# A change to a kernel

A Trainium2 kernel in Tile. Each change is traced through the code before it is run; then its result is given, and at the end why.

## The inputs

From the reference program:

~~~python
D_MODEL = 1024
BATCH = 1
SEQ = 4096
DEPTH = 1
CTX_LEN = 256
GRID_W = 64
D_HGRN = 512
HGRN_HEADS = 4
HGRN_HEAD_DIM = D_HGRN // HGRN_HEADS
HGRN_CHUNK = 64
D_CONV = 512
CONV_WIDTH = 31
D_MIX = D_HGRN + D_CONV
SPLITS = [D_HGRN, 2 * D_HGRN, 3 * D_HGRN, 4 * D_HGRN, 5 * D_HGRN,
          5 * D_HGRN + D_CONV, 5 * D_HGRN + 2 * D_CONV]
D_IN = 5 * D_HGRN + 3 * D_CONV
EPS = 1e-6
kernel_name = "hymba_hgrn2_conformer_dit_block"
_first_inputs = setup_inputs
_narrow_inputs = setup_inputs
_drawn_inputs = setup_inputs
def setup_inputs(seed: int = 0) -> dict:
    key = jax.random.key(seed)
    ks = jax.random.split(key, 20)
    nrm = jax.random.normal
    f32 = jnp.float32
    return {
        "x": nrm(ks[0], (BATCH, SEQ, D_MODEL), f32),
        "c": nrm(ks[1], (BATCH, D_MODEL), f32),
        "ctx": nrm(ks[2], (BATCH, CTX_LEN, D_MODEL), f32),
        "c_ctx": nrm(ks[3], (D_MODEL,), f32),
        "norm_g": 1.0 + 0.02 * nrm(ks[4], (DEPTH, D_MODEL), f32),
        "w_mod": 0.5 * D_MODEL ** -0.5 * nrm(ks[5], (DEPTH, D_MODEL, 3 * D_MODEL), f32),
        "b_mod": 0.02 * nrm(ks[6], (DEPTH, 3 * D_MODEL), f32),
        "w_in": D_MODEL ** -0.5 * nrm(ks[7], (DEPTH, D_MODEL, D_IN), f32),
        "lb_logits": 0.5 * nrm(ks[8], (DEPTH + 1, 2, D_HGRN), f32),
        "hgrn_norm_g": 1.0 + 0.02 * nrm(ks[9], (DEPTH, D_HGRN), f32),
        "conv_w": CONV_WIDTH ** -0.5 * nrm(ks[10], (DEPTH, CONV_WIDTH, D_CONV), f32),
        "conv_b": 0.02 * nrm(ks[11], (DEPTH, D_CONV), f32),
        "conv_ln_g": 1.0 + 0.02 * nrm(ks[12], (DEPTH, D_CONV), f32),
        "conv_ln_b": 0.02 * nrm(ks[13], (DEPTH, D_CONV), f32),
        "w_out": D_MIX ** -0.5 * nrm(ks[14], (DEPTH, D_MIX, D_MODEL), f32),
        "final_norm_g": 1.0 + 0.02 * nrm(ks[15], (D_MODEL,), f32),
    }
def setup_inputs(seed=0):
    import zlib
    import numpy as np
    out = dict(_first_inputs(seed))
    spreads = {}
    factors = {'ctx': 8.0,
     'c_ctx': 8.0,
     'norm_g': 8.0,
     'b_mod': 3.95,
     'hgrn_norm_g': 28.505,
     'conv_b': 24.531,
     'conv_ln_g': 40.192,
     'conv_ln_b': 39.072,
     'final_norm_g': 8.283}
    for name, (base, spread) in spreads.items():
        noise = np.random.default_rng([zlib.crc32(name.encode()), seed]).standard_normal(out[name].shape)
        drawn = base * np.exp(spread * noise) if base else spread * noise
        out[name] = __import__('jax').numpy.asarray(drawn.astype(out[name].dtype))
    for name, factor in factors.items():
        out[name] = (out[name] * factor).astype(out[name].dtype)
    return out
def setup_inputs(seed=0):
    out = dict(_narrow_inputs(seed))
    wider = {'hgrn_norm_g': 4.59, 'conv_ln_g': 4.67, 'conv_ln_b': 4.64, 'final_norm_g': 3.25}
    for name, times in wider.items():
        mean = out[name].mean()
        out[name] = (mean + times * (out[name] - mean)).astype(out[name].dtype)
    return out
def setup_inputs(seed=0):
    import zlib
    import numpy as np
    out = dict(_drawn_inputs(seed))
    spreads = {}
    factors = {}
    for name, (base, spread) in spreads.items():
        noise = np.random.default_rng([zlib.crc32(name.encode()), seed]).standard_normal(out[name].shape)
        drawn = base * np.exp(spread * noise) if base else spread * noise
        out[name] = __import__('jax').numpy.asarray(drawn.astype(out[name].dtype))
    for name, factor in factors.items():
        out[name] = (out[name] * factor).astype(out[name].dtype)
    return out
~~~

## The kernel

This version passes the check below. Parts that the changes do not touch are left out, as marked.

~~~python
from contextlib import ExitStack
import concourse.bass as bass
from concourse import mybir
from concourse._compat import with_exitstack
from concourse.masks import make_identity
F16 = mybir.dt.float16
BF16 = mybir.dt.bfloat16
F32 = mybir.dt.float32
F32R = mybir.dt.float32r
I32 = mybir.dt.int32
U8 = mybir.dt.uint8
AF = mybir.ActivationFunctionType
ALU = mybir.AluOpType
AX = mybir.AxisListType
PSUM = bass.MemoryType.PSUM
DRAM = bass.MemoryType.DRAM
P = 128
D = 1024
KC = D // P
T = 4096
TB = 256
NB = T // TB
CTX = 256
NH = 4
GW = 64
TAPS = 31
HALF = TAPS // 2
H = P // 2
EPS = 1e-6
# ... lines 30 to 33 left out
R_NG, R_BM, R_LB, R_HG, R_CB, R_LG, R_LBI = 0, 8, 32, 48, 52, 56, 60
NROW = 64
def merge(*gens):
    runs = []
    for n, g in gens:
        runs.append([0, n, g])
    while runs:
        r = min(runs, key=lambda r: r[0] / r[1])
        try:
            next(r[2])
            r[0] += 1
        except StopIteration:
            runs.remove(r)
def chain(*gs):
    for g in gs:
        yield from g
# ... lines 50 to 53 left out
def idle(n):
    for _ in range(n):
        yield
def rsqrt(nc, pool, out, v, n, tag, eng=None):
    eng = eng or nc.gpsimd
    y, t, h = out, pool.tile([P, n], F32, tag=tag + "t", name=tag + "t"), v
    nc.vector.tensor_scalar(y.bitcast(I32), v.bitcast(I32), -0.5, float(0x5F3759DF), ALU.mult, ALU.add)
    if n == 1:
        h = pool.tile([P, n], F32, tag=tag + "h", name=tag + "h")
        eng.tensor_scalar(h, v, -0.5, 0.0, ALU.mult, ALU.add)
    for _ in range(3):
        if n == 1:
            eng.tensor_scalar(t, y, y, h, ALU.mult, ALU.mult)
            eng.tensor_scalar(y, t, 1.5, y, ALU.add, ALU.mult)
        else:
            eng.tensor_tensor(t, y, y, ALU.mult)
            eng.tensor_tensor(t, t, v, ALU.mult)
            eng.tensor_scalar(t, t, -0.5, 1.5, ALU.mult, ALU.add)
            eng.tensor_tensor(y, y, t, ALU.mult)
# ... lines 73 to 78 left out
):
    nc = tc.nc
    x, cx, out = x[0], cx[0], out[0]
    w_mod, w_in, w_out, conv_w = w_mod[0], w_in[0], w_out[0], conv_w[0]
    cp = ctx.enter_context(tc.tile_pool(name="cp", bufs=1))
    sm = ctx.enter_context(tc.tile_pool(name="sm", bufs=2))
    dr = ctx.enter_context(tc.tile_pool(name="dr", bufs=1, space=DRAM))
    ps_pr = ctx.enter_context(tc.tile_pool(name="ps_pr", bufs=2, space=PSUM))
    ps_tr = ctx.enter_context(tc.tile_pool(name="ps_tr", bufs=2, space=PSUM))
    ps_lv = ctx.enter_context(tc.tile_pool(name="ps_lv", bufs=2, space=PSUM))
# ... lines 89 to 91 left out
    ident = const([P, P], name="ident")
    make_identity(nc, ident)
    ones = const([P, P], name="ones")
    nc.vector.memset(ones, 1.0)
    vec = const([P, NROW], name="vec")
# ... lines 97 to 99 left out
    lbv = const([P, 2, NH], name="lbv")
    oml = const([P, 2, NH], name="oml")
    gv = const([P, 2, KC], name="gv")
    shv = const([P, 2, KC], name="shv")
    ra = const([P, 2], name="ra")
    es = const([P, 2, 8], name="es")
    aTd = [dr.tile([P, 2, KC, TB], F16, tag=f"aTd{b}", name=f"aTd{b}") for b in range(NB)]
    opd = [dr.tile([P, NH * P], F32, tag=f"opd{g}", name=f"opd{g}") for g in range(T // P)]
    qbd = [dr.tile([P, NH * P], F32, tag=f"qbd{g}", name=f"qbd{g}") for g in range(T // P)]
    ubd = [dr.tile([P, NH * P], F32, tag=f"ubd{g}", name=f"ubd{g}") for g in range(T // P)]
# ... lines 110 to 115 stand in the diff
        e = sm.tile([P, 2], F32, tag="expo", name="expo")[:, 0 : ssq.shape[1]]
        nc.vector.tensor_scalar(e, ssq, 2.0 ** -80, None, ALU.max)
        ei = e.bitcast(I32)
        nc.vector.tensor_scalar(ei, ei, 24, 23, ALU.logical_shift_right, ALU.logical_shift_left)
        nc.vector.tensor_scalar(out_r, e, 2.0 ** 64, None, ALU.mult)
        nc.vector.reciprocal(out_s, out_r)
        nc.vector.tensor_scalar(out_s, out_s, 2.0 ** 14, None, ALU.mult)
    sc2 = const([P, KC, 2], name="sc2")
    rwall = const([P, 8, 2], name="rwall")
    def group_scale(ssq, g):
        with tc.high_priority():
            tot = sm.tile([P, 1], F32, tag="tot", name="tot")
            nc.vector.tensor_reduce(tot, ssq, AX.X, ALU.add)
            pb = ps_lv.tile([P, 512], F32, tag="lv", name="pb")
            nc.tensor.matmul(pb[:, 0:1], ones, tot, start=True, stop=True)
            rw = rwall[:, g, :]
            tot2 = sm.tile([P, 1], F32, tag="tot2", name="tot2")
# ... lines 133 to 137 left out
    def split_chunk(hi, lo, st, g, dve=False):
        rw = rwall[:, g, 0:1]
        if dve:
            nc.vector.tensor_scalar(hi, st, rw, None, ALU.mult)
        else:
            nc.scalar.activation(hi, st, AF.Copy, scale=rw)
        nc.vector.scalar_tensor_tensor(lo, st, rw, hi, ALU.mult, ALU.subtract)
    def win_rows(g, k, n):
        return w_in[k * P : (k + n) * P, 512 * g : 512 * g + 512].rearrange("(k p) n -> p k n", p=P)
    wp = ctx.enter_context(tc.tile_pool(name="wp", bufs=1))
    e1 = ctx.enter_context(tc.tile_pool(name="e1", bufs=1))
    with ExitStack() as s1:
        W = {g: wp.tile([P, 2, KC, 512], F16, tag=f"w{g}", name=f"w{g}") for g in (G_ZF, G_V, G_U, G_UG)}
        pair = wp.tile([P, 2, 2, KC, 512], F16, tag="pair", name="pair")
        W[G_ZB], W[G_Q] = pair[:, 0], pair[:, 1]
        m1 = s1.enter_context(tc.tile_pool(name="m1", bufs=1))
        marks = {"sig": []}
        def after(ins):
            return tc.issue_after(ins.ins)
# ... lines 157 to 167 stand in the diff
            nc.vector.tensor_scalar(ssq, ssq, 1.0 / D, EPS, ALU.mult, ALU.add)
            rsqrt(nc, sm, r, ssq, 2, "xr")
            for i in range(2):
                nc.vector.tensor_scalar(xt[i], xt[i], r[:, i : i + 1], None, ALU.mult)
            yield
            for hf in range(2):
                if spread and hf:
                    A = e1.tile([P, 4, TB], F32, tag="f", name="A2", bufs=2)
                else:
                    A = e1.tile([P, 4, TB], F32, tag="A", name="A")
                for k2 in range(2):
                    if spread and hf:
                        ps = ps_o.tile([P, 2, TB], F32, tag="o", name="ps_x")
                    else:
                        ps = ps_tr.tile([P, 2, TB], F32, tag="tr", name="ps_x")
                    for kk in range(2):
                        k = hf * 4 + k2 * 2 + kk
                        for i in range(2):
                            nc.tensor.transpose(ps[:, kk, i * P : (i + 1) * P], xt[i][:, k * P : (k + 1) * P], ident)
                    for kk in range(2):
                        k = hf * 4 + k2 * 2 + kk
                        nc.scalar.activation(A[:, k2 * 2 + kk, :], ps[:, kk, :], AF.Identity,
                                             scale=gv[:, which, k : k + 1], bias=shv[:, which, k : k + 1])
                    yield
                sl = slice(hf * 4, hf * 4 + 4)
                nc.vector.tensor_copy(aT[:, 0, sl, :], A)
# ... lines 194 to 199 stand in the diff
            for j in range(2):
                n = 0
                for wi, ai in PASSES:
                    for k in range(KC):
                        nc.tensor.matmul(ps[:, j, :], w[:, wi, k, (ct + j) * P : (ct + j + 1) * P], aT[:, ai, k, :],
# ... lines 205 to 208 left out
        def proj_v(which, aT, vt, i):
            pv = ps_pr.tile([P, 512], F32, tag="pr", name="pv")
            n = 0
            for wi, ai in PASSES:
                for k in range(KC):
                    nc.tensor.matmul(pv, aT[:, ai, k, i * P : (i + 1) * P], W[G_V][:, wi, k, :], start=n == 0, stop=n == 23)
# ... lines 215 to 217 left out
            nc.scalar.activation(vt, pv, AF.Copy, scale=es[:, which, G_V : G_V + 1])
            yield
        def proj_f(which, aT, fts):
            for d, g in ((0, G_ZF), (1, G_ZB)):
                for ct in (0, 2):
                    ps = ps_pr.tile([P, 2, TB], F32, tag="pr", name="ps_z")
                    yield from proj_cm(ps, W[g], aT, ct)
                    for gi in range(2):
                        ins = nc.scalar.activation(fts[gi][:, d, ct : ct + 2, :], ps[:, :, gi * P : (gi + 1) * P],
                                                   AF.Sigmoid, scale=es[:, which, g : g + 1])
                    if which:
                        marks["sig"].append(ins)
                    for gi in range(2):
                        for j in range(2):
                            fa = fts[gi][:, d, ct + j, :]
                            nc.vector.tensor_scalar(fa, fa, oml[:, d, ct + j : ct + j + 1], lbv[:, d, ct + j : ct + j + 1],
                                                    ALU.mult, ALU.add)
                    yield
        masks = m1.tile([P, len(LEVELS), H], U8, name="masks")
        s_f = m1.tile([P, NH, P], F32, name="s_f")
        S = 512
        def raw(g):
            return W[g].rearrange("p a k n -> p (a k n)").bitcast(F32).rearrange("p (k n) -> p k n", n=512)
        def new_X():
# ... lines 242 to 248 stand in the diff
        def load_w(g, parts, k=0):
            for t in parts:
                n = t.shape[1]
                nc.sync.dma_start(t, win_rows(g, k, n))
                k += n
        def halves(t, n=4):
            return [t[:, i : i + n, :] for i in range(0, t.shape[1], n)]
        def scale_w(g, parts):
            ssq = sm.tile([P, 8], F32, tag="ssq", name="ssq")
            k = 0
            for i, t in enumerate(parts):
                n = t.shape[1]
                nc.scalar.activation(W[g].bitcast(BF16)[:, 0, k : k + n, :], t, AF.Square, accum_out=ssq[:, i : i + 1])
                k += n
            group_scale(ssq[:, 0 : len(parts)], g)
# ... lines 264 to 270 left out
        rows = m1.tile([NROW, P], F32, tag="sg", name="rows")
        cols = m1.tile([16, P], F32, tag="KT", name="cols")
        cwr = m1.tile([TAPS, 512], F32, tag="yr", name="cwr")
        for r0, src in ((R_C, c[0]), (R_CC, c_ctx)):
            nc.sync.dma_start(cols[r0 : r0 + 8, :], src.rearrange("(r p) -> r p", p=P))
        MOD = (2, 3, 0, 1)
        mod_st = {2: halves(raw(G_UG)), 3: halves(raw(G_U)), 0: halves(raw(G_Q)), 1: [new_X(), new_X()]}
        def load_mod(j, n):
            for i in range(0, KC, n):
# ... lines 280 to 282 left out
        for r0, src in ((R_NG, norm_g[0]), (R_BM, b_mod[0]), (R_LB, lb_logits.rearrange("a b n -> (a b n)")),
                        (R_HG, hgrn_norm_g[0]), (R_CB, conv_b[0]), (R_LG, conv_ln_g[0]), (R_LBI, conv_ln_b[0])):
# ... lines 285 to 296 left out
        pv1 = ps_lv.tile([P, 512], F32, tag="lv", name="pv1")
# ... lines 298 to 303 left out
        pv0 = ps_lv.tile([P, 512], F32, tag="lv", name="pv0")
# ... lines 305 to 310 left out
        pc0 = ps_lv.tile([P, 512], F32, tag="lv", name="pc0")
# ... lines 312 to 326 left out
                pt = ps_lv.tile([P, 512], F32, tag="lv", name="pt")
# ... lines 328 to 331 left out
        tmp8 = const([P, 2, KC], name="tmp8")
        tmps = const([P, 2, KC], name="tmps")
# ... lines 334 to 336 left out
        with tc.high_priority():
            for i in range(2):
                nc.vector.tensor_tensor(shv[:, i, :], mcol[:, 0:8, i], vec[:, R_BM : R_BM + 8], ALU.add)
                nc.vector.tensor_tensor(gv[:, i, :], mcol[:, 8:16, i], vec[:, R_BM + 8 : R_BM + 16], ALU.add)
                nc.vector.scalar_tensor_tensor(gv[:, i, :], gv[:, i, :], 1.0, vec[:, R_NG : R_NG + 8], ALU.add, ALU.mult)
            nc.vector.tensor_tensor(tmp8, gv, gv, ALU.mult)
            nc.vector.tensor_tensor(tmps, shv, shv, ALU.mult)
            nc.vector.scalar_tensor_tensor(tmp8, tmp8, 1024.0, tmps, ALU.mult, ALU.add)
            nc.vector.tensor_scalar(tmp8, tmp8, 2.0, None, ALU.mult)
            nc.vector.tensor_reduce(bnd, tmp8, AX.X, ALU.add)
            pb0 = ps_lv.tile([P, 512], F32, tag="lv", name="pb0")
# ... lines 348 to 350 left out
            for i in (1, 0):
                nc.vector.tensor_scalar(gv[:, i, :], gv[:, i, :], ta[:, i : i + 1], None, ALU.mult)
                nc.vector.tensor_scalar(shv[:, i, :], shv[:, i, :], ta[:, i : i + 1], None, ALU.mult)
        evac_scale(G_ZF)
        with tc.high_priority():
            for _ in prep_ctx:
                pass
        load_w(G_ZB, raws[G_ZB])
        scale_w(G_ZB, raws[G_ZB])
        evac_scale(G_ZB)
# ... lines 361 to 366 stand in the diff
        load_w(G_V, raws[G_V])
        it = e1.tile([P, H], I32, tag="q", name="it", bufs=2)
        ip = e1.tile([P, H], I32, tag="q", name="ip", bufs=2)
        nc.gpsimd.iota(it, pattern=[[1, H]], base=0, channel_multiplier=0)
        nc.gpsimd.iota(ip, pattern=[[0, H]], base=0, channel_multiplier=1)
        nc.vector.tensor_scalar(ip, ip, H - 1, None, ALU.bitwise_and)
        nc.vector.tensor_tensor(it, it, ip, ALU.bitwise_xor)
        for li, h in enumerate(LEVELS):
            nc.vector.tensor_scalar(ip, it, li, None, ALU.logical_shift_right)
            nc.vector.tensor_scalar(masks[:, li, :], ip, 1, None, ALU.is_equal)
        def later_weights():
            for g in (G_V, G_Q, G_UG, G_U):
                if g != G_V:
                    raws[g] = halves(new_X(), 2) + halves(new_X(), 2) if g == G_Q else small_tiles()
                    load_w(g, raws[g])
                i = {G_V: 0, G_Q: 1, G_UG: 2, G_U: 3}[g]
                if i:
                    with after(marks["sig"][i - 1]):
                        scale_w(g, raws[g])
                else:
                    scale_w(g, raws[g])
                evac_scale(g)
                yield from split_w(g, raws[g])
        N_LW = 4 + 4 + 8 + 8
        def new_f(gi):
            return e1.tile([P, 2, NH, P], F32, tag="f", name="f", bufs=2)
        def new_v():
            return m1.tile([P, NH, P], F32, tag="v", name="v", bufs=2)
        def double_f(ft, FL, h):
# ... lines 396 to 399 left out
            else:
                a = fap(FL, flo(h), [[508, 2], [2, n]])
                b = fap(FL, flo(h) + 1, [[508, 2], [2, n]])
            nc.vector.tensor_tensor(fap(FL, flo(2 * h), [[508, 2], [1, n]]), a, b, ALU.mult)
        def flo(h):
            return {2: 0, 4: 256, 8: 384, 16: 448, 32: 480, 64: 496, 128: 504}[h]
        def half(ft, FL, h, b):
# ... lines 407 to 409 left out
            return fap(FL, flo(h) + b, [[508, 2], [2, n], [0, h]])
        def xhalf(X, h, b, i0, step, cnt):
            n = S // (2 * h)
            dims = [[step, cnt], [2 * h, n]] + ([[1, h]] if h > 1 else [])
            return fap(X, i0 * S + b * h, dims)
        def keys_to_u(X, vt, d):
            pk = ps_tr.tile([P, NH, P], F32, tag="tr", name="pk")
            for hd in range(NH):
                nc.tensor.transpose(pk[:, hd, :], X[:, 3 * d, hd * P : (hd + 1) * P], ident)
            KT = m1.tile([P, NH, P], F32, tag="KT", name="KT", bufs=1)
# ... lines 420 to 427 left out
        def new_FL():
            return m1.tile([P, 2, 508], F32, tag="FL", name="FL", bufs=2)
# ... lines 430 to 439 left out
        def context_states(fc, vc):
            Xs, FLs = [], []
            for gi in range(2):
                X = new_X()
                nc.vector.tensor_scalar(fap(X, 0, [[3 * S, 2], [1, S]]), fc[gi].rearrange("p d h t -> p d (h t)"), -1.0, 1.0, ALU.mult, ALU.add)
                Xs.append(X)
                FLs.append(new_FL())
            h = 1
            while h < P:
                for gi in range(2):
                    X, FL = Xs[gi], FLs[gi]
                    for d in range(2):
                        n = S // (2 * h)
                        xa = xhalf(X, h, d, 3 * d, S, 1)
                        if h == 1:
                            fa = fap(fc[gi], d * S + (1 - d), [[0, 1], [2, n]])
                        else:
                            fa = fap(FL, d * 508 + flo(h) + (1 - d), [[0, 1], [2, n], [0, h]])
                        nc.vector.tensor_tensor(xa, xa, fa, ALU.mult)
                    double_f(fc[gi], FL, h)
                yield
                h *= 2
            f0, f1 = FLs[0][:, :, 504:508], FLs[1][:, :, 504:508]
            nc.vector.tensor_copy(s_f, keys_to_u(Xs[0], vc[0], 0))
            yield
            nc.vector.tensor_copy(s_b, keys_to_u(Xs[1], vc[1], 1))
            yield
            update(s_f, f1[:, 0, :], keys_to_u(Xs[1], vc[1], 0))
            yield
            update(s_b, f0[:, 1, :], keys_to_u(Xs[0], vc[0], 1))
            yield
        N_CST = 11
        def project_fq(aT, d):
            d["f"] = [new_f(0), new_f(1)]
            yield from proj_f(0, aT, d["f"])
            d["q"] = [e1.tile([P, NH, P], F32, tag="q", name="q", bufs=2) for _ in range(2)]
            for ct in (0, 2):
                ps = ps_pr.tile([P, 2, TB], F32, tag="pr", name="ps_q")
                yield from proj_cm(ps, W[G_Q], aT, ct)
                for gi in range(2):
                    nc.scalar.activation(d["q"][gi][:, ct : ct + 2, :], ps[:, :, gi * P : (gi + 1) * P], AF.Copy, scale=es[:, 0, G_Q : G_Q + 1])
                yield
        N_FQ = 12
# ... lines 483 to 507 left out
        def row_conv(b, d):
# ... lines 509 to 515 left out
            for j in range(TAPS):
# ... lines 517 to 519 left out
                lo, hi = max(0, -dl), min(GW, GW - dl)
# ... lines 521 to 527 left out
        N_CONV = 2 * TAPS
        def hgrn(b, d):
            fts, Xs, FLs = d["f"], [new_X(), new_X()], [new_FL(), new_FL()]
            SD = m1.tile([P, 2, NH, H], F32, tag="SD", name="SD", bufs=1)
            def scores(keys, queries):
                pl = ps_lv.tile([P, 2, NH, H], F32, tag="lv", name="pl")
# ... lines 534 to 539 left out
            for gi in range(2):
                X, q = Xs[gi], d["q"][gi]
# ... lines 542 to 546 left out
                kap = m1.tile([P, NH, P], F32, tag="km", name="kap", bufs=3)
                nc.vector.tensor_tensor(kap.rearrange("p h t -> p (h t)"), X[:, 0, :], X[:, 3, :], ALU.add)
                kaps.append(kap)
                if gi == 1:
                    pl = scores(kaps, lambda gi, hd, t0: d["q"][gi][:, hd, t0 : t0 + H])
                    nc.scalar.copy(SD, pl)
                yield
            for li, h in enumerate(LEVELS):
                n = S // (2 * h)
                kms = []
                for gi in range(2):
                    km = m1.tile([P, NH, P], F32, tag="km", name="km", bufs=3)
                    kd = [[2 * h, n], [h, 2]] + ([[1, h]] if h > 1 else [])
                    ks = [[2 * h, n], [3 * S + h, 2]] + ([[1, h]] if h > 1 else [])
                    nc.scalar.copy(fap(km, 0, kd), fap(Xs[gi], 0, ks))
                    kms.append(km)
                qs = [[2 * h, H // (2 * h)], [S + h, 2]] + ([[1, h]] if h > 1 else [])
                pl = scores(kms, lambda gi, hd, t0: fap(Xs[gi], S + hd * P + t0, qs))
                for gi in range(2):
                    f, X, FL = fts[gi], Xs[gi], FLs[gi]
                    xa, xb = xhalf(X, h, 0, 0, S, 2), xhalf(X, h, 1, 2, S, 2)
                    nc.vector.tensor_tensor(xa, xa, half(f, FL, h, 1), ALU.mult)
                    nc.vector.tensor_tensor(xb, xb, half(f, FL, h, 0), ALU.mult)
                    double_f(f, FL, h)
                    if gi == 1:
                        nc.vector.copy_predicated(SD, fap(masks, li * H, [[0, 2 * NH], [1, H]]), pl)
                    yield
            h = H
            pl = ps_lv.tile([P, 2, NH, H], F32, tag="lv", name="pl")
            for gi in range(2):
                for hd in range(NH):
# ... lines 578 to 591 stand in the diff
                double_f(f, FL, h)
                nc.sync.dma_start(qbd[g], X[:, 1, :])
# ... lines 594 to 600 stand in the diff
                for hd in range(NH):
                    nc.tensor.matmul(po[:, hd, :], SC[:, hd, :], v[:, hd, :], start=True, stop=False)
                    nc.tensor.matmul(po[:, hd, :], X[:, 2, hd * P : (hd + 1) * P], s_f[:, hd, :], start=False, stop=True)
                update(s_f, FL[:, 0, 504:508], pu)
                osb = m1.tile([P, NH, P], F32, tag="ub", name="osb", bufs=2)
                nc.scalar.copy(osb, po)
                nc.sync.dma_start(opd[g], osb.rearrange("p h t -> p (h t)"))
                yield
                pu = keys_to_u(X, v, 1)
                ub = m1.tile([P, NH, P], F32, tag="ub", name="ub", bufs=2)
                nc.scalar.copy(ub, pu)
                nc.sync.dma_start(ubd[g], ub.rearrange("p h t -> p (h t)"))
                yield
        N_HGRN = 22
# ... lines 615 to 628 stand in the diff
                pg = ps_o.tile([P, 512], F32, tag="o", name="pg")
                nc.tensor.matmul(pg, ones, acc[:, sl], start=True, stop=True)
                nc.vector.tensor_tensor(bt[:, sl], bt[:, sl], pg, ALU.add)
            nc.sync.dma_start(gtd, bt)
            yield
# ... lines 634 to 650 stand in the diff
            split_chunk(hl[:, 0, :], hl[:, 1, :], t, g)
# ... lines 652 to 667 stand in the diff
            for i, y in ((0, hi), (1, lo)):
                for n in range(2):
                    nc.sync.dma_start(wod[i][n][:, k, :], y[:, 512 * n : 512 * n + 512].bitcast(F32))
            yield
        side = {1: [gate_rows()], 2: [scale_w2(G_GA), scale_w2(G_GB)]}
        for i in range(4):
            side[3 + i] = [split_w2(G_GA, i), split_w2(G_GB, i)]
            side[7 + i] = [split_wo(2 * i), split_wo(2 * i + 1)]
        W2, late = {}, {}
        def load_w2():
            def gate_w(g, old):
                W2[g] = wp.tile([P, 2, KC, 512], F16, tag=f"w{old}", name=f"w2_{g}")
                for i in range(4):
                    nc.sync.dma_start(W2[g][:, :, 2 * i : 2 * i + 2, :].rearrange("p a k n -> p a (k n)"), w2d[g][i])
            def columns(b):
                nc.sync.dma_start(late["gu"][:, :, b * TB : (b + 1) * TB], gud[b])
# ... lines 684 to 693 left out
            for n, old in ((0, G_U), (1, G_V)):
                W2[0, n] = wp.tile([P, KC, 512], F32R, tag=f"w{old}", name=f"wo0{n}")
                nc.gpsimd.dma_start(W2[0, n], wod[0][n])
                yield
        N_W2 = 9
        blk = [{} for _ in range(NB)]
        aTs = {0: aT0}
        cur = {}
# ... lines 702 to 708 stand in the diff
                nc.sync.dma_start(aTd[b], aTs[b])
            else:
                late["gu"] = wp.tile([P, 2, T], F32, tag="pair", name="gu_all")
                late["yc"] = e1.tile([P, 2, 4, TB], F32, tag="aT", name="ycs", bufs=2)
            gens = [(N_HGRN, hgrn(b, d)), (N_CONV * 5 // 4, chain(idle(N_CONV // 4), row_conv(b, d)))]
            proj = [project_uv(b, aTs[b], d)]
            n_proj = N_UV
            if b + 1 < NB:
                proj.append(project_fq(aTs[b + 1], blk[b + 1]))
                n_proj += N_FQ
            else:
                n_proj *= 2
            gens.append((n_proj, chain(*proj)))
            if b in side:
# ... lines 723 to 729 stand in the diff
    with ExitStack() as s2:
# ... lines 731 to 737 stand in the diff
        def gates(b, d):
            aT = d["aT"]
            d["ga"] = e1.tile([P, 2, 512], F32, tag="f", name="ga", bufs=2)
            for i in (1, 0):
                ps = ps_pr.tile([P, 512], F32, tag="pr", name="ps_ga")
                n = 0
                for wi, ai in PASSES:
                    for k in range(KC):
                        nc.tensor.matmul(ps, aT[:, ai, k, i * P : (i + 1) * P], Wa[:, wi, k, :], start=n == 0, stop=n == 23)
# ... lines 747 to 749 left out
                nc.scalar.activation(d["ga"][:, i, :], ps, AF.Silu, scale=es[:, 0, G_GA : G_GA + 1])
            d["gb"] = []
            for ct in (0, 2):
                ps = ps_pr.tile([P, 2, TB], F32, tag="pr", name="ps_gb")
                for j in range(2):
                    n = 0
                    for wi, ai in PASSES:
                        for k in range(KC):
                            nc.tensor.matmul(ps[:, j, :], Wb[:, wi, k, (ct + j) * P : (ct + j + 1) * P], aT[:, ai, k, :],
# ... lines 759 to 762 left out
                if b % 2:
                    gb = e1.tile([P, 2, TB], F32, tag="q", name="gb", bufs=2)
                else:
                    gb = e1.tile([P, 2, TB], F32, tag=f"gu{2 - ct // 2}", name="gb")
                nc.scalar.activation(gb, ps, AF.Silu, scale=es[:, 0, G_GB : G_GB + 1])
                d["gb"].append(gb)
        N_GATE = 14
        def col_conv(b, d):
# ... lines 771 to 774 left out
            r0 = b * TB // GW
            nr = TB // GW
            for i in range(2):
                nc.vector.tensor_scalar(yc[:, 2 + i, :], gu_all[:, i, b * TB : (b + 1) * TB], convw[:, 2 + i, HALF : HALF + 1],
                                        vec[:, R_CB + 2 + i : R_CB + 3 + i], ALU.mult, ALU.add)
            yield
            for j in range(TAPS):
                dl = j - HALF
                lo, hi = max(r0, -dl), min(r0 + nr, GW - dl)
                if dl == 0:
                    continue
                for i in range(2):
                    if lo < hi:
                        ya = yc[:, 2 + i, (lo - r0) * GW : (hi - r0) * GW]
                        nc.vector.scalar_tensor_tensor(ya, gu_all[:, i, (lo + dl) * GW : (hi + dl) * GW], convw[:, 2 + i, j : j + 1],
                                                       ya, ALU.mult, ALU.add)
                    yield
        N_COL = 2 * TAPS - 1
        def load_group2(g, d):
            op = ops[:, g % 2]
            nc.sync.dma_start(op.rearrange("p h t -> p (h t)"), opd[g])
            qb = m2.tile([P, NH, P], F32, tag="qb", name="qb", bufs=1)
            nc.sync.dma_start(qb.rearrange("p h t -> p (h t)"), qbd[g])
            ub = m2.tile([P, NH, P], F32, tag="ub", name="ub", bufs=1)
            nc.sync.dma_start(ub.rearrange("p h t -> p (h t)"), ubd[g])
            d[g] = (op, ub, qb)
        def group_in(g, d):
            gi = g % 2
# ... lines 803 to 809 stand in the diff
                nc.tensor.matmul(pi[:, hd, :], qb[:, hd, :], s_b[:, hd, :], start=True, stop=True)
            nc.vector.tensor_tensor(op, pi, op, ALU.add)
            for hd in range(NH):
                nc.vector.scalar_tensor_tensor(s_b[:, hd, :], s_b[:, hd, :], fb_all[:, g, hd : hd + 1], ub[:, hd, :], ALU.mult, ALU.add)
            yield
            ps = ps_tr.tile([P, 512], F32, tag="tr", name="ps_c")
            for j in range(4):
                nc.tensor.transpose(ps[:, j * P : (j + 1) * P], yc[:, j, tk], ident)
            bs = sm.tile([P, 6], F32, tag="bs", name="bs")
            ba = sm.tile([P, 2], F32, tag="ba", name="ba")
            nc.vector.bn_stats(bs, ps)
            nc.vector.bn_aggr(ba, bs)
            nc.vector.tensor_scalar(ba[:, 1:2], ba[:, 1:2], EPS, None, ALU.add)
            r = sm.tile([P, 1], F32, tag="lnr", name="lnr")
            rsqrt(nc, sm, r, ba[:, 1:2], 1, "lnr")
            nm = sm.tile([P, 1], F32, tag="lnm", name="lnm")
            nc.gpsimd.tensor_tensor(nm, ba[:, 0:1], r, ALU.mult)
            nc.gpsimd.tensor_scalar(nm, nm, -1.0, 0.0, ALU.mult, ALU.add)
            yn = e1.tile([P, NH, P], F32, tag="gu0", name="yn")
# ... lines 829 to 835 stand in the diff
            ro = sm.tile([P, NH], F32, tag="or", name="or")
            rsqrt(nc, sm, ro, sq, NH, "or")
            yield
            ps = ps_tr.tile([P, NH, P], F32, tag="tr", name="ps_d")
            for j in range(4):
                nc.tensor.transpose(ps[:, j, :], yn[:, j, :], ident)
            for j in range(4):
                nc.scalar.activation(yn[:, j, :], ps[:, j, :], AF.Silu, scale=vec[:, R_LG + j : R_LG + j + 1],
                                     bias=vec[:, R_LBI + j : R_LBI + j + 1])
            yield
            for hd in range(NH):
                nc.scalar.activation(op[:, hd, :], op[:, hd, :], AF.Copy, scale=ro[:, hd : hd + 1])
            nc.vector.tensor_tensor(op, op, d["ga"][:, gi, :].rearrange("p (h t) -> p h t", t=P), ALU.mult)
# ... lines 849 to 851 left out
            yh = m2.tile([P, 2, NH, P], F32R, tag="yh", name="yh", bufs=2)
            yl = m2.tile([P, 2, NH, P], F32R, tag="yl", name="yl", bufs=2)
            nc.scalar.copy(yh[:, 1], yn)
            nc.vector.tensor_tensor(yl[:, 1], yn, yh[:, 1].bitcast(F32), ALU.subtract)
            yield
            ps = ps_tr.tile([P, NH, P], F32, tag="tr", name="ps_o")
            for hd in range(NH):
                nc.tensor.transpose(ps[:, hd, :], op[:, hd, :], ident)
            nc.scalar.copy(yh[:, 0], ps)
            nc.vector.tensor_tensor(yl[:, 0], ps, yh[:, 0].bitcast(F32), ALU.subtract)
            d["y", g] = (yh, yl, xt)
            yield
        N_IN = 7
        def group_out(g, d):
            yh, yl, h = d["y", g]
            hs = sm.tile([P, 2], F32, tag="hs", name="hs")
            for nh in range(2):
                sl = slice(nh * 512, nh * 512 + 512)
                py = ps_o.tile([P, 512], F32, tag="o", name="py")
                n = 0
                for y, wi in ((yh, 0), (yh, 1), (yl, 0)):
                    for k in range(KC):
                        nc.tensor.matmul(py, y[:, k // 4, k % 4, :], W2[wi, nh][:, k, :], start=n == 0, stop=n == 23)
                        n += 1
# ... lines 876 to 882 stand in the diff
            nc.vector.tensor_tensor(hv, hs[:, 0:1], hs[:, 1:2], ALU.add)
            nc.vector.tensor_scalar(hv, hv, 1.0 / D, EPS, ALU.mult, ALU.add)
            rsqrt(nc, sm, r, hv, 1, "hr")
            nc.vector.scalar_tensor_tensor(h, h, r, fng, ALU.mult, ALU.mult)
            nc.sync.dma_start(out[g * P : (g + 1) * P, :], h)
# ... lines 888 to 890 left out
        ds[NB - 1]["aT"] = aTs[NB - 1]
        merge((N_COL, col_conv(NB - 1, ds[NB - 1])), (N_GATE, gates(NB - 1, ds[NB - 1])))
        fng = e1.tile([P, D], F32, tag="A", name="fng")
        fg1 = final_norm_g.rearrange("(o n) -> o n", o=1)
        nc.sync.dma_start(fng, bass.AP(fg1.tensor, fg1.offset, [[0, P], [1, D]]))
        load_group2(NG - 1, ds[NB - 1])
        for n in range(2):
            W2[1, n] = m2.tile([P, KC, 512], F32R, tag=f"wo1{n}", name=f"wo1{n}")
            for k in range(0, KC, 4):
                nc.gpsimd.dma_start(W2[1, n][:, k : k + 4, :], wod[1][n][:, k : k + 4, :])
        pend = None
        for g in range(NG, -1, -1):
            gens = []
            if g < NG:
                gens.append((N_OUT, group_out(g, ds[g // 2])))
            if g > 0:
                if g > 1:
                    load_group2(g - 2, ds[(g - 2) // 2])
                gens.append((N_IN, group_in(g - 1, ds[(g - 1) // 2])))
# ... lines 910 to 922 left out
def kernel(**inputs):
# ... lines 924 to 930 left out
    for name in _INS:
        a = _np.ascontiguousarray(inputs[name])
        arrays[f"in_{name}_dram"] = a
        args.append(nc.dram_tensor(f"in_{name}_dram", a.shape, _mybir.dt.from_np(a.dtype), kind="ExternalInput").ap())
    for i, (shape, dtype) in enumerate(_OUTS):
        dt = _mybir.dt.from_np(_np.dtype(dtype))
        args.append(nc.dram_tensor(f"out_{i}_dram", shape, dt, kind="ExternalOutput").ap())
# ... lines 938 to 942 left out
~~~

## The check

Each version is built for the chip and then run in the instruction-level simulator with its race detector on. The run must end, and the outputs must be finite and agree with the reference within bounds. A version can fail by a data race, a semaphore race, a deadlock, NaN or inf, wrong values, a read of memory that it has not written, or a refusal by the build. The simulator fills memory that was never written with NaN and refuses most reads of bytes that still belong to an earlier tile. Tile gives a tile its slot at its first write; tiles of one tag take their slots in the order in which the code first writes them, while other ready work may be reordered; a deadlock over slots is found when the kernel is built. The race detector takes semaphore waits and drains, with what follows from them, as order. Queue order serves between TensorE's matmuls and transposes, except in the row-tile case below; on another engine it does not order a compute instruction's write after an earlier compute instruction's read, whatever the distance. It also counts as data races, when nothing orders them, two engines on one PSUM bank and 32-partition quadrant, reads included; two matmuls from different row tiles of one tiling mode into one bank and quadrant; and two Pool instructions in which different Q7 cores both read or both write the same 16 partitions, the cores being counted from each operand's start partition. A wait on an engine's compute instruction covers its earlier compute instructions. Most reads of SBUF or PSUM bytes last written under another tensor's name are refused, padding included.

## Change 1, to the kernel above

~~~diff
--- before.py
+++ after.py
@@ -110,6 +110,7 @@
     yrd = [dr.tile([P, 2, TB], F32, tag=f"yrd{b}", name=f"yrd{b}") for b in range(NB)]
     gud = [dr.tile([P, 2, TB], F32, tag=f"gud{b}", name=f"gud{b}") for b in range(NB)]
     gtd = dr.tile([P, D], F32, tag="gtd", name="gtd")
+    gsd = dr.tile([2, D], F32, tag="gsd", name="gsd")
     w2d = {g: [dr.tile([P, 2, 2 * 512], F16, tag=f"w2d{g}_{i}", name=f"w2d{g}_{i}") for i in range(4)] for g in (G_GA, G_GB)}
     wod = [[dr.tile([P, KC, 512], F32, tag=f"wod{i}_{n}", name=f"wod{i}_{n}") for n in range(2)] for i in range(2)]
     def exponent(out_s, out_r, ssq):
@@ -157,11 +158,11 @@
         def prep(src, r0, which, aT, spread=False):
             xt, ssq = [], sm.tile([P, 2], F32, tag="xssq", name="xssq")
             for i in range(2):
-                t = e1.tile([P, D], F32, tag="xt", name="xt", bufs=3)
+                t = e1.tile([P, D], F32, tag="xt", name="xt", bufs=2)
                 nc.sync.dma_start(t, src[r0 + i * P : r0 + (i + 1) * P, :])
                 xt.append(t)
             for i in range(2):
-                junk = e1.tile([P, D], BF16, tag="junk", name="junk")
+                junk = e1.tile([P, D], BF16, tag="A", name="junk")
                 nc.scalar.activation(junk, xt[i], AF.Square, accum_out=ssq[:, i : i + 1])
             yield
             r = sm.tile([P, 2], F32, tag="xr", name="xr")
@@ -194,6 +195,31 @@
                 marks["aT"] = nc.vector.tensor_tensor(aT[:, 1, sl, :], A, aT[:, 0, sl, :], ALU.subtract)
                 yield
         N_PREP = 8
+        def prep_rows(r0, aT):
+            xt, ssq = [], sm.tile([P, 2], F32, tag="xssq", name="xssq")
+            for i in range(2):
+                t = e1.tile([P, D], F32, tag="xt", name="xt", bufs=2)
+                nc.sync.dma_start(t, x[r0 + i * P : r0 + (i + 1) * P, :])
+                xt.append(t)
+            for i in range(2):
+                junk = e1.tile([P, D], BF16, tag="A", name="junk")
+                nc.scalar.activation(junk, xt[i], AF.Square, accum_out=ssq[:, i : i + 1])
+            yield
+            r = sm.tile([P, 2], F32, tag="xr", name="xr")
+            nc.vector.tensor_scalar(ssq, ssq, 1.0 / D, EPS, ALU.mult, ALU.add)
+            rsqrt(nc, sm, r, ssq, 2, "xr")
+            yield
+            for i in range(2):
+                nc.vector.scalar_tensor_tensor(xt[i], xt[i], r[:, i : i + 1], gs[:, 0, :], ALU.mult, ALU.mult)
+                nc.vector.tensor_tensor(xt[i], xt[i], gs[:, 1, :], ALU.add)
+                yield
+                hl = e1.tile([P, 2, D], F16, tag="A", name="hl")
+                nc.scalar.copy(hl[:, 0, :], xt[i])
+                nc.vector.tensor_tensor(hl[:, 1, :], xt[i], hl[:, 0, :], ALU.subtract)
+                for j in range(2):
+                    nc.sync.dma_start_transpose(aT[:, j, :, i * P : (i + 1) * P], hl[:, j, :])
+                yield
+        N_ROWS = 6
         def new_aT():
             return e1.tile([P, 2, KC, TB], F16, tag="aT", name="aT", bufs=2)
         def proj_cm(ps, w, aT, ct):
@@ -242,7 +268,7 @@
             return m1.tile([P, 4, S], F32, tag="X", name="X", bufs=2)
         def small_tiles():
             res = []
-            for pool, tag, n, bufs in ((m1, "km", 3, 3), (e1, "gu0", 1, 1), (e1, "gu1", 1, 1), (e1, "gu2", 1, 1), (m1, "SC", 2, 2)):
+            for pool, tag, n, bufs in ((m1, "km", 3, 3), (e1, "gu0", 1, 1), (e1, "gu1", 1, 1), (e1, "gu2", 1, 1), (m1, "SC", 1, 1), (m1, "SD", 1, 1)):
                 for _ in range(n):
                     res.append(pool.tile([P, 1, 512], F32, tag=tag, name="raw", bufs=bufs))
             return res
@@ -361,6 +387,14 @@
         with after(marks["aT"]):
             for _ in split_w(G_ZB, raws[G_ZB]):
                 pass
+        gs = m1.tile([P, 2, D], F32, name="gs")
+        pgs = ps_lv.tile([P, 512], F32, tag="lv", name="pgs")
+        gsr = m1.tile([KC, 2, P], F32, tag="KT", name="gsr")
+        for i, t in enumerate((gv, shv)):
+            nc.tensor.transpose(pgs[0:KC, i * P : (i + 1) * P], t[:, 0, :], ident)
+        nc.vector.tensor_copy(gsr.rearrange("k a p -> k (a p)"), pgs[0:KC, 0 : 2 * P])
+        nc.sync.dma_start(gsd.rearrange("a (k p) -> k a p", p=P), gsr)
+        nc.sync.dma_start(gs, bass.AP(gsd.tensor, gsd.offset, [[0, P], [D, 2], [1, D]]))
         aT0 = new_aT()
         prep_x0 = prep(x, 0, 0, aT0)
         next(prep_x0)
@@ -578,14 +612,8 @@
                     lo, hi = slice(hd * P, hd * P + H), slice(hd * P + H, hd * P + P)
                     nc.tensor.matmul(pl[0:H, gi, hd, :], Xs[gi][:, 0, lo], Xs[gi][:, 2, hi], start=True, stop=True)
                     nc.tensor.matmul(pl[H:P, gi, hd, :], Xs[gi][:, 3, hi], Xs[gi][:, 1, lo], start=True, stop=True)
-            SCs = []
             for gi in range(2):
                 f, X, FL, g = fts[gi], Xs[gi], FLs[gi], 2 * b + gi
-                SC = m1.tile([P, NH, P], F32, tag="SC", name="SC", bufs=2)
-                for t0 in (0, H):
-                    nc.scalar.copy(SC[t0 : t0 + H, :, t0 : t0 + H], SD[t0 : t0 + H, gi])
-                    nc.scalar.copy(SC[t0 : t0 + H, :, H - t0 : P - t0], pl[t0 : t0 + H, gi])
-                SCs.append(SC)
                 xa, xb = xhalf(X, h, 0, 0, S, 2), xhalf(X, h, 1, 2, S, 2)
                 nc.vector.tensor_tensor(xa, xa, half(f, FL, h, 1), ALU.mult)
                 nc.vector.tensor_tensor(xb, xb, half(f, FL, h, 0), ALU.mult)
@@ -594,7 +622,11 @@
                 nc.vector.tensor_copy(fb_all[:, g, :], FL[:, 1, 504:508])
                 yield
             for gi in range(2):
-                X, FL, SC, v, g = Xs[gi], FLs[gi], SCs[gi], d["v"][gi], 2 * b + gi
+                X, FL, v, g = Xs[gi], FLs[gi], d["v"][gi], 2 * b + gi
+                SC = m1.tile([P, NH, P], F32, tag="SC", name="SC", bufs=1)
+                for t0 in (0, H):
+                    nc.scalar.copy(SC[t0 : t0 + H, :, t0 : t0 + H], SD[t0 : t0 + H, gi])
+                    nc.scalar.copy(SC[t0 : t0 + H, :, H - t0 : P - t0], pl[t0 : t0 + H, gi])
                 pu = keys_to_u(X, v, 0)
                 yield
                 po = ps_o.tile([P, NH, P], F32, tag="o", name="po")
@@ -615,14 +647,14 @@
         def gate_rows():
             acc = e1.tile([P, D], F32, tag="A", name="gacc")
             for k in range(KC):
-                t = e1.tile([P, D], F32, tag="xt", name="wmt", bufs=3)
+                t = e1.tile([P, D], F32, tag="xt", name="wmt", bufs=2)
                 nc.sync.dma_start(t, w_mod[k * P : (k + 1) * P, 2 * D : 3 * D])
                 if k == 0:
                     nc.vector.tensor_scalar(acc, t, sc2[:, k, 0:1], None, ALU.mult)
                 else:
                     nc.vector.scalar_tensor_tensor(acc, t, sc2[:, k, 0:1], acc, ALU.mult, ALU.add)
                 yield
-            bt = e1.tile([P, D], F32, tag="xt", name="bt", bufs=3)
+            bt = e1.tile([P, D], F32, tag="xt", name="bt", bufs=2)
             nc.sync.dma_start(bt, bass.AP(b_mod.tensor, b_mod.offset + 2 * D, [[0, P], [1, D]]))
             for j in range(2):
                 sl = slice(512 * j, 512 * j + 512)
@@ -634,17 +666,17 @@
         def scale_w2(g):
             ssq = sm.tile([P, 8], F32, tag="ssq", name="ssq")
             for i in range(4):
-                t = e1.tile([P, 2, 512], F32, tag="xt", name="wst", bufs=3)
+                t = e1.tile([P, 2, 512], F32, tag="xt", name="wst", bufs=2)
                 nc.sync.dma_start(t, win_rows(g, 2 * i, 2))
                 yield
                 yield
-                junk = e1.tile([P, 2, 512], BF16, tag="junk", name="sqj")
+                junk = e1.tile([P, 2, 512], BF16, tag="A", name="sqj")
                 nc.scalar.activation(junk, t, AF.Square, accum_out=ssq[:, i : i + 1])
                 yield
             group_scale(ssq[:, 0:4], g)
             evac_scale(g)
         def split_w2(g, i):
-            t = e1.tile([P, 2 * 512], F32, tag="xt", name="wst", bufs=3)
+            t = e1.tile([P, 2 * 512], F32, tag="xt", name="wst", bufs=2)
             nc.sync.dma_start(t.rearrange("p (k n) -> p k n", n=512), win_rows(g, 2 * i, 2))
             yield
             hl = e1.tile([P, 2, 2 * 512], F16, tag="A", name="hl")
@@ -652,16 +684,16 @@
             nc.sync.dma_start(w2d[g][i], hl)
             yield
         def split_wo(k):
-            gt = e1.tile([P, D], F32, tag="xt", name="gt", bufs=3)
+            gt = e1.tile([P, D], F32, tag="xt", name="gt", bufs=2)
             nc.sync.dma_start(gt, gtd)
-            t = e1.tile([P, D], F32, tag="xt", name="wst", bufs=3)
+            t = e1.tile([P, D], F32, tag="xt", name="wst", bufs=2)
             nc.sync.dma_start(t, w_out[k * P : (k + 1) * P, :])
             yield
             if k < 4:
                 nc.vector.scalar_tensor_tensor(t, t, vec[:, R_HG + k : R_HG + k + 1], gt, ALU.mult, ALU.mult)
             else:
                 nc.vector.tensor_tensor(t, t, gt, ALU.mult)
-            hi = e1.tile([P, D], F32R, tag="xt", name="hi", bufs=3)
+            hi = e1.tile([P, D], F32R, tag="xt", name="hi", bufs=2)
             lo = e1.tile([P, D], F32R, tag="A", name="lo")
             nc.scalar.copy(hi, t)
             nc.vector.tensor_tensor(lo, t, hi.bitcast(F32), ALU.subtract)
@@ -702,7 +734,7 @@
         lw = later_weights()
         merge((N_CTX, context(cur)), (8, part(lw, 8)), (N_PREP, prep_x0))
         aTs[1] = new_aT()
-        merge((N_CST, context_states(*cur["c"])), (N_FQ, project_fq(aTs[0], blk[0])), (N_LW - 8, lw), (N_PREP, prep(x, TB, 0, aTs[1])))
+        merge((N_CST, context_states(*cur["c"])), (N_FQ, project_fq(aTs[0], blk[0])), (N_LW - 8, lw), (N_ROWS, prep_rows(TB, aTs[1])))
         for b in range(NB):
             d = blk[b]
             if b < NB - 1:
@@ -723,7 +755,7 @@
                 gens.append((26, chain(*side[b])))
             if b + 2 < NB:
                 aTs[b + 2] = new_aT()
-                gens.append((2 * N_PREP, chain(idle(N_PREP), prep(x, (b + 2) * TB, 0, aTs[b + 2]))))
+                gens.append((2 * N_ROWS, chain(idle(N_ROWS), prep_rows((b + 2) * TB, aTs[b + 2]))))
             if b == NB - 1:
                 gens.append((N_W2, load_w2()))
             merge(*gens)
@@ -731,7 +763,7 @@
         Wa, Wb = W2[G_GA], W2[G_GB]
         gu_all, ycs = late["gu"], late["yc"]
         m2 = s2.enter_context(tc.tile_pool(name="m2", bufs=1, reuse_waits="tile"))
-        ops = e1.tile([P, 2, NH, P], F32, tag="xt", name="ops", bufs=3)
+        ops = m2.tile([P, 2, NH, P], F32, name="ops")
         def load_block(b, d):
             d["aT"] = new_aT()
             nc.sync.dma_start(d["aT"], aTd[b])
@@ -803,7 +835,7 @@
             op, ub, qb = d[g]
             yc = d["yc"]
             tk = slice(gi * P, (gi + 1) * P)
-            xt = e1.tile([P, D], F32, tag="xt", name="xt", bufs=3)
+            xt = e1.tile([P, D], F32, tag="xt", name="xt", bufs=2)
             nc.sync.dma_start(xt, x[g * P : (g + 1) * P, :])
             pi = ps_lv.tile([P, NH, P], F32, tag="lv", name="pi")
             for hd in range(NH):
@@ -829,7 +861,7 @@
             nc.scalar.activation(yn.rearrange("p h t -> p (h t)"), ps, AF.Identity, scale=r, bias=nm)
             yield
             sq = sm.tile([P, NH], F32, tag="osq", name="osq")
-            junk = e1.tile([P, 512], BF16, tag="junk", name="jk")
+            junk = m2.tile([P, 512], BF16, tag="junk", name="jk")
             for hd in range(NH):
                 nc.scalar.activation(junk[:, 0:P], op[:, hd, :], AF.Square, accum_out=sq[:, hd : hd + 1])
             nc.vector.tensor_scalar(sq, sq, 1.0 / P, EPS, ALU.mult, ALU.add)
@@ -876,7 +908,7 @@
                         if n % 6 == 0:
                             yield
                 nc.vector.tensor_tensor(h[:, sl], py, h[:, sl], ALU.add)
-                junk = e1.tile([P, 512], BF16, tag="junk", name="jk")
+                junk = m2.tile([P, 512], BF16, tag="junk", name="jk")
                 nc.scalar.activation(junk, h[:, sl], AF.Square, accum_out=hs[:, nh : nh + 1])
             r = sm.tile([P, 1], F32, tag="hr", name="hr")
             hv = sm.tile([P, 1], F32, tag="hv", name="hv")
~~~

### Trace

1. The hunks in order.
- `gsd`: new DRAM tile [2, D].
- `prep`: tag `xt` goes from 3 slots to 2, and `junk` moves to tag `A` of `e1` (one slot, 4 KiB).
- New `prep_rows`: tags `xt` and `A`, reads `gs`, fills `aT` with `dma_start_transpose`. `N_ROWS = 6`.
- `small_tiles`: `SC` 2 becomes `SC` 1 plus `SD` 1.
- `gs` (m1, [P, 2, D]), `pgs` (PSUM tag `lv`), `gsr` (tag `KT`), and two DMAs through `gsd`.
- `hgrn`: `SC` is built inside the second `gi` loop, with one slot.
- `gate_rows`, `scale_w2`, `split_w2`, `split_wo`: `xt` has 2 slots, and `sqj` is on tag `A`.
- The merges use `prep_rows` with weights 6 and 12.
- Phase 2: `ops` and `junk` move to `m2`, and `xt` has 2 slots.

2. Space. Phase 1 loses one `xt` slot (4096 B), `junk` (2048 B) and one `SC` slot (2048 B), 8192 B in all. It gains `gs`, 2·1024·4 = 8192 B. The net is 0 B. Phase 2 loses 6144 B of `e1` and gains 4096 + 1024 = 5120 B in `m2`, a net of −1024 B. The SBUF total does not grow in either phase.

3. `small_tiles` count: 3 + 1 + 1 + 1 + 1 + 1 = 8 tiles of 512 fp32. `SD` is [P, 2, 4, 64], which is 512 fp32, so the size matches its tag. Eight chunks are what KC asks for.

4. The `gs` path. `gv[:, 0, :]` is [128, 8], so the transpose gives [8, 128] in `pgs[0:8, 0:128]` and then columns 128 to 255. That is 1 KiB, inside one bank. The copy reads exactly `pgs[0:KC, 0 : 2 * P]`, all of it written. `gsr` goes to `gsd` as k, a, p. The broadcast read `[[0, P], [D, 2], [1, D]]` takes both rows whole. `gv` and `shv` already carry `ta` when they are transposed. `gsd` is written before `gs` is read. This assumes that Tile follows the DRAM tile through `bass.AP(gsd.tensor, ...)`; no printed line shows that being refused.

5. Transpose operands: `hl[:, j, :]` is F16 [128, 1024], 128 partitions, issued from sync. The destination is SBUF, and its offset `i * P` is 256 B, a multiple of 32. By the Trainium skill's DMA page, an X-bar transpose is HWDGE only, of 2-byte elements, with a partition count that is a multiple of 16. All of that holds. Every transpose printed is on the sync queue, so there is a single stream. The destination order k, t at partition p matches `t (k p) -> p k t`, provided the builder takes a 3-D output that way; its code is not printed.

6. `SC` with one slot. For t0 = 0 the copies cover columns 0:64 and 64:128 of rows 0:64. For t0 = 64 they cover 64:128 and 0:64 of rows 64:128. The tile is full. The second `SC` waits for the `po` matmuls of gi = 0, which do not depend on the second `SC`. `pl` of `lv` stays live until gi = 1, and the next `lv` user in `hgrn` comes after that. `group_scale` takes the other `lv` slot. This closes.

7. Tags `xt` (2 slots) and `A` (1 slot) under `merge`. Question: does any side generator hold one of them while `prep_rows` needs both? `merge` picks the least `r[0] / r[1]`, the first in the list on a tie, and the side chain is appended before the prep chain. Between these two, order is therefore the step number over 26 for the side and over 12 for the prep.

8. Prep steps. Steps 0 to 5 are idle. Step 6 (0.500) writes `xt[0]`, `xt[1]` and the two `junk` tiles. Step 7 (0.583) is the rsqrt. Step 8 (0.667) scales i = 0. Step 9 (0.750) writes `hl` for i = 0, the last reader of `xt[0]`. Steps 10 and 11 (0.833, 0.917) do i = 1.

9. b = 1, `gate_rows`: 8 yields in the loop and one at the end, so it is done at 9/26 = 0.35. `gacc` on tag `A` is last read before the prep's step at 0.5. No overlap.

10. b = 3 and later. `split_w2` and `split_wo` each yield twice, so two of them end by 4/26 = 0.15. In `split_wo`, `gt`, `t` and `hi` want three tiles of two slots. `gt` is last read by the multiply, before `hi` is first written by `nc.scalar.copy(hi, t)`, so `hi` takes its slot. These trips close.

11. b = 2: `scale_w2(G_GA)` and `scale_w2(G_GB)`, three yields per i.
- Steps 0, 3, 6, 9 write `t` of GA, and steps 2, 5, 8, 11 square it.
- Step 12 (0.4615) ends GA and writes GB's first `t` through `nc.sync.dma_start(t, win_rows(g, 2 * i, 2))`.
- Step 13 falls at 0.500, a tie that the side takes, and only yields.
- Prep step 6 (0.500) comes next.
- Side step 14 (0.538) is `nc.scalar.activation(junk, t, AF.Square, ...)`, the only reader of that `t`.

12. Slots at that point. GB's `t` holds one `xt` slot and the prep's `xt[0]` takes the other. `xt[1]` then needs one back.
- `xt[0]` is released only after `hl`, code that follows.
- `t` is released only after its Square, whose output is `sqj`, a tile of tag `A`.
- `A` tiles are first written in code order: prep junk 0, prep junk 1, then `sqj`.
- Prep junk 1 is written by the Square that reads `xt[1]`.
- So `xt[1]` waits on `t`'s release, that on the Square into `sqj`, that on prep junk 1, and that on `xt[1]`. The cycle is closed.

13. Could reordering break it? Other ready work may move, but the first writes within tag `A` may not, and neither may those within `xt`. Releasing `xt[0]` instead needs `hl`, which stands behind `sqj` in tag `A`. Before the change, the third `xt` slot held `xt[1]` beside `t`, so nothing waited.

14. The same trip holds a second cycle. Side step 15 (0.577) writes the next `t`, and step 17 (0.654) squares it into `A`, before `hl` of prep step 9 (0.750). That `t` needs `xt[0]`'s slot, whose release needs `hl`, which is ordered after that `sqj`. So even if the first tie had fallen otherwise, b = 2 would lock.

15. Phase 2. `group_in` holds one `xt` until `group_out` of the next trip, so two slots serve two groups. `ops` is in `m2`, with its halves selected by g % 2. Nothing here is met before the build stops.

16. Ranking. The slot cycle at b = 2 holds on every permitted schedule and should be found while the kernel is built, before any value or race can be checked. The open points, the 3-D transpose output and the hand-built DRAM access pattern, are only possible faults. The forecast is a deadlock over slots of `xt` and `A` in the merge of block 2.

Verdict before the run: it deadlocks (chance of passing: 5 in 100).

### Result

The version deadlocked.

~~~text
DeadlockException: Deadlock detected!
Tile gu_all_16964 (needed by I-17508, InstDMACopy from kernel.py::715) is waiting for a slot of tag 'pair' of pool 'wp' (bufs=1); all of that tag's slots are held by pair_262.
Tile xt_4132 (needed by I-4133, InstDMACopy from kernel.py::202) is waiting for a slot of tag 'xt' (without tag= or offset=, a tile's tag is its name) of pool 'e1' (bufs=2); all of that tag's slots are held by wst_4093, xt_4130.
Tile km_4805 (needed by I-4806, InstTensorCopy from kernel.py::595) is waiting for a slot of tag 'km' (without tag= or offset=, a tile's tag is its name) of pool 'm1' (bufs=3); all of that tag's slots are held by kap_4694, kap_4756, km_4803.
If the tiles on a line above must be live at the same time, raise bufs= for their tag or give some of them another tag.
  line 970, in kernel: with _tile.TileContext(nc, schedule_with_timeline_sim=True) as tc:
~~~

## Why change 1 failed

Another version passed the same check. Against the failing version (the hunks that bear on the fault; 2 others are left out):

~~~diff
--- before.py
+++ after.py
@@ -196,30 +196,29 @@
                 yield
         N_PREP = 8
         def prep_rows(r0, aT):
-            xt, ssq = [], sm.tile([P, 2], F32, tag="xssq", name="xssq")
             for i in range(2):
                 t = e1.tile([P, D], F32, tag="xt", name="xt", bufs=2)
+                hl = e1.tile([P, 2, D], F16, tag="A", name="hl")
                 nc.sync.dma_start(t, x[r0 + i * P : r0 + (i + 1) * P, :])
-                xt.append(t)
-            for i in range(2):
-                junk = e1.tile([P, D], BF16, tag="A", name="junk")
-                nc.scalar.activation(junk, xt[i], AF.Square, accum_out=ssq[:, i : i + 1])
-            yield
-            r = sm.tile([P, 2], F32, tag="xr", name="xr")
-            nc.vector.tensor_scalar(ssq, ssq, 1.0 / D, EPS, ALU.mult, ALU.add)
-            rsqrt(nc, sm, r, ssq, 2, "xr")
-            yield
-            for i in range(2):
-                nc.vector.scalar_tensor_tensor(xt[i], xt[i], r[:, i : i + 1], gs[:, 0, :], ALU.mult, ALU.mult)
-                nc.vector.tensor_tensor(xt[i], xt[i], gs[:, 1, :], ALU.add)
-                yield
-                hl = e1.tile([P, 2, D], F16, tag="A", name="hl")
-                nc.scalar.copy(hl[:, 0, :], xt[i])
-                nc.vector.tensor_tensor(hl[:, 1, :], xt[i], hl[:, 0, :], ALU.subtract)
+                yield
+                ssq = sm.tile([P, 1], F32, tag="xssq", name="xssq")
+                nc.scalar.activation(hl[:, 0, :].bitcast(BF16), t, AF.Square, accum_out=ssq)
+                nc.vector.tensor_scalar(ssq, ssq, 1.0 / D, EPS, ALU.mult, ALU.add)
+                r = sm.tile([P, 1], F32, tag="xr", name="xr")
+                rsqrt(nc, sm, r, ssq, 1, "xq")
+                yield
+                for sl in (slice(0, 512), slice(512, D)):
+                    ts = t[:, sl]
+                    nc.vector.scalar_tensor_tensor(ts, ts, r, gs[:, 0, sl], ALU.mult, ALU.mult)
+                    yield
+                    nc.vector.tensor_tensor(ts, ts, gs[:, 1, sl], ALU.add)
+                    nc.scalar.copy(hl[:, 0, sl], ts)
+                    yield
+                    nc.vector.tensor_tensor(hl[:, 1, sl], ts, hl[:, 0, sl], ALU.subtract)
+                    yield
                 for j in range(2):
                     nc.sync.dma_start_transpose(aT[:, j, :, i * P : (i + 1) * P], hl[:, j, :])
-                yield
-        N_ROWS = 6
+        N_ROWS = 16
         def new_aT():
             return e1.tile([P, 2, KC, TB], F16, tag="aT", name="aT", bufs=2)
         def proj_cm(ps, w, aT, ct):
@@ -667,40 +669,40 @@
             ssq = sm.tile([P, 8], F32, tag="ssq", name="ssq")
             for i in range(4):
                 t = e1.tile([P, 2, 512], F32, tag="xt", name="wst", bufs=2)
+                junk = e1.tile([P, 2, 512], BF16, tag="A", name="sqj")
                 nc.sync.dma_start(t, win_rows(g, 2 * i, 2))
                 yield
                 yield
-                junk = e1.tile([P, 2, 512], BF16, tag="A", name="sqj")
                 nc.scalar.activation(junk, t, AF.Square, accum_out=ssq[:, i : i + 1])
                 yield
             group_scale(ssq[:, 0:4], g)
             evac_scale(g)
         def split_w2(g, i):
             t = e1.tile([P, 2 * 512], F32, tag="xt", name="wst", bufs=2)
+            hl = e1.tile([P, 2, 2 * 512], F16, tag="A", name="hl")
             nc.sync.dma_start(t.rearrange("p (k n) -> p k n", n=512), win_rows(g, 2 * i, 2))
             yield
-            hl = e1.tile([P, 2, 2 * 512], F16, tag="A", name="hl")
             split_chunk(hl[:, 0, :], hl[:, 1, :], t, g)
             nc.sync.dma_start(w2d[g][i], hl)
             yield
         def split_wo(k):
-            gt = e1.tile([P, D], F32, tag="xt", name="gt", bufs=2)
-            nc.sync.dma_start(gt, gtd)
-            t = e1.tile([P, D], F32, tag="xt", name="wst", bufs=2)
-            nc.sync.dma_start(t, w_out[k * P : (k + 1) * P, :])
-            yield
-            if k < 4:
-                nc.vector.scalar_tensor_tensor(t, t, vec[:, R_HG + k : R_HG + k + 1], gt, ALU.mult, ALU.mult)
-            else:
-                nc.vector.tensor_tensor(t, t, gt, ALU.mult)
-            hi = e1.tile([P, D], F32R, tag="xt", name="hi", bufs=2)
-            lo = e1.tile([P, D], F32R, tag="A", name="lo")
-            nc.scalar.copy(hi, t)
-            nc.vector.tensor_tensor(lo, t, hi.bitcast(F32), ALU.subtract)
-            for i, y in ((0, hi), (1, lo)):
-                for n in range(2):
-                    nc.sync.dma_start(wod[i][n][:, k, :], y[:, 512 * n : 512 * n + 512].bitcast(F32))
-            yield
+            for n in range(2):
+                sl = slice(512 * n, 512 * n + 512)
+                gw = e1.tile([P, 2, 512], F32, tag="xt", name="gw", bufs=2)
+                hl = e1.tile([P, 2, 512], F32R, tag="A", name="hl")
+                nc.sync.dma_start(gw[:, 0, :], gtd[:, sl])
+                nc.sync.dma_start(gw[:, 1, :], w_out[k * P : (k + 1) * P, sl])
+                yield
+                w = gw[:, 1, :]
+                if k < 4:
+                    nc.vector.scalar_tensor_tensor(w, w, vec[:, R_HG + k : R_HG + k + 1], gw[:, 0, :], ALU.mult, ALU.mult)
+                else:
+                    nc.vector.tensor_tensor(w, w, gw[:, 0, :], ALU.mult)
+                nc.scalar.copy(hl[:, 0, :], w)
+                nc.vector.tensor_tensor(hl[:, 1, :], w, hl[:, 0, :].bitcast(F32), ALU.subtract)
+                for i in range(2):
+                    nc.sync.dma_start(wod[i][n][:, k, :], hl[:, i, :].bitcast(F32))
+                yield
         side = {1: [gate_rows()], 2: [scale_w2(G_GA), scale_w2(G_GB)]}
         for i in range(4):
             side[3 + i] = [split_w2(G_GA, i), split_w2(G_GB, i)]
~~~

The message shows `xt_4132` waiting at `prep_rows`'s input DMA while `wst_4093` and `xt_4130` hold both `xt` slots. The block is likely 2, where `scale_w2` runs beside `prep_rows`.

There `scale_w2(G_GB)` writes its first `wst` at side call 12 (12/26). `prep_rows` starts at call 6 of 12, writing `xt[0]`, `xt[1]` and two `junk` tiles of tag `A`. The Square that frees `wst` comes at side call 14 (14/26), into `sqj`, also tag `A`, which has one slot.

First writes keep code order. So `xt[1]` waits for `wst`, `wst` for `sqj`, `sqj` for the second `junk`, and that `junk` for `xt[1]`. `xt[0]` cannot help, because its `hl` stands later in tag `A`. The deciding rule, slots taken at the first write and in code order within a tag, comes from the check's statement. The `gu_all` and `km` lines are likely consequences.

The repaired `prep_rows` cures it. Each row group takes one `xt` tile and one `hl`, which serves as Square scratch and then holds both halves, so the holder of `A` never waits for a second `xt`. Moving `junk = e1.tile(...)` above the DMA in `scale_w2` leaves its first write, the Square, where it was.

On a chip. The build stops while the instructions are being ordered, so no program exists and nothing reaches a chip.

The trace in hindsight. Step 12 decided it: the four-link cycle fits the holders `wst_4093` and `xt_4130`, though the message does not name tag `A`. Steps 8 and 11 recount correctly: prep call 6 at 6/12, side calls 12 and 14 at 0.4615 and 0.538.

Step 14's second cycle is not in the passing version, whose `prep_rows` holds one `xt` tile and takes its `hl` at call 17 of 32, before the Square of side call 14.

Steps 4 and 5 rested partly on unprinted builder behaviour. The passing version's printed lines keep the 3-D transpose output, so the build takes it. They still read `gs`, but the hunks shown do not print how it is filled, so they do not settle the `gsd` broadcast. The failing build stopped before any value check.

To carry over. When a change cuts a tag's slots and moves scratch onto another shared one-slot tag, list the first writes of both tags in merged order for every pair of interleaved generators. Check that no holder of one tag needs a later tile of the other whose own first write waits, directly or through the code order within a tag, for that holder's slot.
